# A change to a kernel

A Trainium2 kernel in raw Bass. Each change is traced through the code before it is run; then its result is given, and at the end why.

## The inputs

From the reference program:

~~~python
D_MODEL = 1024
BATCH = 1
SEQ = 512
DEPTH = 1
GRID_W = 64
CTX_LEN = 256
FNET_DIM = 512
FNET_GROUPS = 4
FNET_GROUP_DIM = FNET_DIM // FNET_GROUPS
HG_DIM = 512
HG_HEADS = 4
HG_HEAD_DIM = HG_DIM // HG_HEADS
HG_CHUNK = 16
D_FF = 2816
CONV_K = 3
N_MOD = 6
EPS = 1e-6
OFF_FNET = 0
OFF_Q = OFF_FNET + FNET_DIM
OFF_FF = OFF_Q + HG_DIM
OFF_FB = OFF_FF + HG_DIM
OFF_I = OFF_FB + HG_DIM
OFF_G = OFF_I + HG_DIM
OFF_GA = OFF_G + HG_DIM
OFF_GB = OFF_GA + D_MODEL
IN_DIM = OFF_GB + D_MODEL
DEPTH_2 = 2
N_MIXERS = 2
RET_HEADS = 4
RET_QK_DIM = D_MODEL // RET_HEADS
RET_V_DIM = 2 * D_MODEL // RET_HEADS
RET_CHUNK = 128
DECAY_EXP_FWD = 5.0
DECAY_EXP_BWD = 5.5
ROPE_BASE = 10000.0
CONV_WIDTH = 3
FFN_HIDDEN = -(-8 * D_MODEL // (3 * 256)) * 256
N_RET_LAYERS = (DEPTH_2 + N_MIXERS - 1) // N_MIXERS
N_CONV_LAYERS = DEPTH_2 // N_MIXERS
_drawn_inputs = setup_inputs
def setup_inputs(seed=0):
    out = dict(first_inputs(seed))
    for name, value in second_inputs(seed + 1).items():
        if name != "x":
            out[name + "_2"] = value
    return out
def setup_inputs(seed=0):
    import zlib
    import numpy as np
    out = dict(_drawn_inputs(seed))
    spreads = {}
    factors = {'ctx': 8.0,
     'c_ctx': 8.0,
     'hg_lb': 8.0,
     'hg_onorm_g': 4.394,
     'ffn_conv_b': 8.0,
     'norm_mix_2': 3.888,
     'norm_ffn_2': 6.544,
     'final_norm_2': 2.698}
    for name, (base, spread) in spreads.items():
        noise = np.random.default_rng([zlib.crc32(name.encode()), seed]).standard_normal(out[name].shape)
        drawn = base * np.exp(spread * noise) if base else spread * noise
        out[name] = jnp.asarray(drawn.astype(out[name].dtype))
    for name, factor in factors.items():
        out[name] = (out[name] * factor).astype(out[name].dtype)
    return out
~~~

## The kernel

This version passes the check below. Parts that the changes do not touch are left out, as marked.

~~~python
from contextlib import ExitStack
import numpy as np
import concourse.bass as bass
from concourse import mybir
F32 = mybir.dt.float32
F32R = mybir.dt.float32r
I32 = mybir.dt.int32
ALU = mybir.AluOpType
ACT = mybir.ActivationFunctionType
P = 128
D = 1024
KT = D // P
L, LC = 512, 256
LT, LCT = L // P, LC // P
GRID = 64
ROWS = L // GRID
FF = 2816
HT = FF // P
HEADS = 4
LEVELS = 7
STEPS = LT * (LEVELS + 1) // 8
# ... lines 22 to 48 left out
    COLS[_name] = _at
    _at += _n
N_COLS = _at
KEYS = LT + LCT
# ... lines 53 to 58 stand in the diff
        self.at, self.i, self.per = at, i, per
    def plus(self, n):
        return Block(self.at + n, self.i, self.per)
    def count(self, n=0):
# ... lines 63 to 66 left out
def program(nc, wstream, ada_kn, ada_nk, x_in, ctx1_in, ctx2_in, cols_in, crow_in, ident_in, masks_in,
            dft1_in, dft2_in, rope_in, dec_in, out):
    with ExitStack() as ctx:
        def sem(name):
            return ctx.enter_context(nc.semaphore(name))
# ... lines 72 to 78 left out
        def sb(name, shape, dt=F32, at=None):
            nbytes = 4 * int(np.prod(shape[1:]))
            return nc.alloc_sbuf_tensor_at(name, shape, dt, offset=region(nbytes) if at is None else at)
# ... lines 82 to 85 left out
        KB = 1024
# ... lines 87 to 92 left out
        r_crow = region(12 * KB)
        crow = sb("crow", [P, 3, D], F32, r_crow)
        dec = sb("dec", [P, DEC_N], F32, r_crow + 4 * KB)
# ... lines 96 to 112 left out
        r_scr = region(12 * KB)
# ... lines 114 to 117 left out
        sq = [sb(f"sq{s}", [P, L], F32, r_scr + 2 * KB * s) for s in range(2)]
        std = sb("std", [P, L], F32, r_scr + 4 * KB)
        rstd = sb("rstd", [P, L], F32, r_scr + 6 * KB)
        tnorm = [sb(f"tnorm{s}", [P, L], F32, r_scr + (8 + 2 * s) * KB) for s in range(2)]
        c_sq, c_std, c_rstd = [], [], []
        for n, at in ((1, r_arena + 72 * KB), (2, r_hx + 16 * KB)):
            c_sq.append([sb(f"c{n}_sq{s}", [P, LC], F32, at + KB * s) for s in range(2)])
            c_std.append(sb(f"c{n}_std", [P, LC], F32, at + 2 * KB))
            c_rstd.append(sb(f"c{n}_rstd", [P, LC], F32, at + 3 * KB if n == 1 else r_crow + 4 * KB))
# ... lines 127 to 133 left out
        r_q, r_k, r_f, r_x, r_v = (r_arena + 16 * KB * n for n in range(5))
# ... lines 135 to 139 left out
        v_x = sb("v_x", [P, LT, L], F32, r_v)
        v_c = sb("v_c", [P, LCT, L], F32, r_v + 8 * KB)
        masks = sb("masks", [P, LEVELS, P], I32, r_v + 12 * KB)
        sig = [sb(f"sig{s}", [P, L + LC], F32, r_scr + 3 * KB * s) for s in range(2)]
        tc = [sb("tc0", [P, 2 * HEADS * LC // 2], F32, r_scr + 6 * KB),
              sb("tc1", [P, 2 * HEADS * LC // 4], F32, r_scr + 10 * KB)]
        kd_c = sb("kd_c", [P, 2, HEADS, LCT, P], F32, r_scr)
        s_init = sb("s_init", [P, 2, HEADS, P], F32, r_scr + 8 * KB)
        ksum = [sb(f"ksum{s}", [P, HEADS, P], F32, r_scr + 2 * KB * s) for s in range(2)]
        kd_x = [sb(f"kd_x{s}", [P, HEADS, P], F32, r_scr + (4 + 2 * s) * KB) for s in range(2)]
        level_k = [sb(f"level_k{s}", [P, HEADS * P], F32, r_scr + (4 + 2 * s) * KB) for s in range(2)]
# ... lines 151 to 153 left out
        ttot = sb("ttot", [P, LT, 2 * HEADS])
        ho = sb("ho", [P, LT, 2, HEADS, P], F32, r_f)
        yb_hi = sb("yb_hi", [P, HEADS, L], F32R, r_q)
        yb_lo = sb("yb_lo", [P, HEADS, L], F32R, r_q + 8 * KB)
# ... lines 158 to 164 stand in the diff
        gate_a = [sb(f"gate_a{s}", [P, L], F32, r_scr + 2 * KB * s) for s in range(2)]
        gate_b = [sb(f"gate_b{s}", [P, L], F32, r_scr + (4 + 2 * s) * KB) for s in range(2)]
        mt = [sb(f"mt{s}", [P, L], F32, r_scr + (8 + 2 * s) * KB) for s in range(2)]
        m_hi = sb("m_hi", [P, KT, L], F32R, r_k)
# ... lines 169 to 173 left out
        zpad = [[sb(f"zpad{s}{k}", [P, ROWS + 2, GRID + 2], F32, r_scr + 2656 * (2 * s + k)) for k in range(2)]
                for s in range(2)]
        sw = [sb(f"sw{s}", [P, L], F32, r_scr + 2 * KB * s) for s in range(2)]
# ... lines 177 to 189 left out
        rt = [sb(f"rt{s}", [P, L], F32, r_scr + (8 + 2 * s) * KB) for s in range(2)]
        rsq = [sb(f"rsq{s}", [P, L], F32, r_scr + 2 * KB * s) for s in range(2)]
# ... lines 192 to 201 left out
        bank = [ctx.enter_context(nc.psum_tensor(f"bank{n}", [P, L], F32)) for n in range(8)]
        bx, by = bank[0:2], bank[2:4]
        bn = bank[5]
        bw = bank[6:8]
        rbanks = [by[0], by[1], bx[0], bx[1], bw[0], bw[1]]
        acc = [[bw[0], bank[4]], [bw[1], bn]]
        raw_ready = [sem(f"raw_ready{s}") for s in range(RAW)]
        hi_ready, lo_ready, block_done = sem("hi_ready"), sem("lo_ready"), sem("block_done")
        x_free, y_free = sem("x_free"), sem("y_free")
# ... lines 211 to 214 left out
        cols_landed, crow_landed, ident_landed = sem("cols_landed"), sem("crow_landed"), sem("ident_landed")
        dft1_landed, dft2_landed, masks_landed = sem("dft1_landed"), sem("dft2_landed"), sem("masks_landed")
# ... lines 217 to 226 left out
        gs_ready = sem("gs_ready")
        level_ready, level_mm, chunk_ready = sem("level_ready"), sem("level_mm"), sem("chunk_ready")
        k_gathered = sem("k_gathered")
        k_turned, kd_copied, upd_mm, upd_done = sem("k_turned"), sem("kd_copied"), sem("upd_mm"), sem("upd_done")
# ... lines 231 to 236 stand in the diff
        tap_done, silu_done, hid_f, hid_h = sem("tap_done"), sem("silu_done"), sem("hid_f"), sem("hid_h")
        hid_l = sem("hid_l")
        ctx2_landed, turned2, rope_landed, dec_landed = (
            sem("ctx2_landed"), sem("turned2"), sem("rope_landed"), sem("dec_landed"))
# ... lines 241 to 263 left out
        def split_hi(act, b):
# ... lines 265 to 270 left out
            nc.scalar.activation(w_hi[nb.at % RING][:], w_raw[nb.at % RAW][:], ACT.Copy).then_inc(hi_ready, 1)
        def split_lo(dve, b):
# ... lines 273 to 276 left out
            nc.vector.tensor_tensor(w_lo[nb.at % RING][:], w_raw[nb.at % RAW][:],
                                    w_hi[nb.at % RING][:].bitcast(F32), ALU.subtract).then_inc(lo_ready, 1)
# ... lines 279 to 284 left out
        def ada_reduce(dve, a, row, i=None, per=0, row_c=None):
# ... lines 286 to 303 left out
            nc.vector.tensor_tensor(dst, ada_sum[:, a % 4:a % 4 + 1], bcol, ALU.add).then_inc(ada_cols, 1)
# ... lines 305 to 347 left out
        def norm_lo(dve, nm, src, n, gain, shift, dst_hi, dst_lo):
            dve.wait_ge(nm.rec, nm.once + 1)
            def rest(j):
                dve.wait_ge(nm.scaled, nm.split_tiles + j + 1)
                dve.wait_ge(nm.hi, nm.split_tiles + j + 1)
                nc.vector.scalar_tensor_tensor(out=dst_lo[:, j, :], in0=tnorm[j % 2][:, :n], scalar=shift(j),
                                               in1=dst_hi[:, j, :].bitcast(F32), op0=ALU.add,
                                               op1=ALU.subtract).then_inc(nm.lo, 1)
# ... lines 356 to 372 left out
        def level_step(c0, r, c):
            return (c0 // 2) * 2 * (LEVELS + 1) + 2 * r + c - c0
# ... lines 375 to 390 left out
                t = t_in.rearrange("p (b h) -> p b h", h=2)
                ins = nc.vector.tensor_tensor(t_out, t[:, :, 0], t[:, :, 1], ALU.mult)
            return ins
        def decay_queries(c, t_in, l):
# ... lines 395 to 400 stand in the diff
        JX = {"turn": 0, "gates": 8, "q": 16, "merge": 28, "up": 44, "turn2": 88, "ret": 96, "sw0": 96 + 10 * HEADS}
        JX["cin"] = JX["sw0"] + HT
        JX["sw1"] = JX["cin"] + 16
        JX["end"] = JX["sw1"] + HT
# ... lines 405 to 416 left out
        def head_blocks(i):
            return ((B_RET, JX["ret"], JY["ret"], 0, 0) if i is None else
                    (B_RET + 12, JX["ret"] + 10, JY["ret"] + 8, 4, 8))
        def take_x(pe, job, i=None, per=0):
            if job >= 2:
                pe.wait_ge(x_free, before(job - 1, i, per))
# ... lines 423 to 432 left out
        def _(sp):
            sp.dma_start(cols[:], cols_in).then_inc(cols_landed, 16)
            sp.dma_start(x_tok[:], x_in).then_inc(x_landed, 16)
            sp.dma_start(ident[:], ident_in).then_inc(ident_landed, 16)
            sp.dma_start(ctx_tok[:], ctx1_in).then_inc(ctx_landed, 16)
            for k in range(KT):
                sp.dma_start(ada_w0[:, k, :], ada_kn[k]).then_inc(ada0_in[k], 16)
                if k == KT // 2:
                    for s in range(RAW):
                        sp.dma_start(w_raw[s][:], wstream[s]).then_inc(raw_ready[s], 16)
            for n in range(3):
# ... lines 444 to 449 stand in the diff
                    sp.wait_ge(lo_ready, i * RAW + (s + 1))
                    sp.dma_start(w_raw[s][:], wstream[bass.ds(n, 1)].rearrange("o p n -> (o p) n"))\
                        .then_inc(raw_ready[s], 16)
            for t in range(LT):
                sp.wait_ge(out_copied, 2 * t + 2)
                sp.dma_start(out[t * P:(t + 1) * P, :], out_tok[:, t, :]).then_inc(out_stored, 16)
            sp.wait_ge(out_stored, 16 * LT)
# ... lines 457 to 535 left out
        def _(pe):
# ... lines 537 to 578 left out
            pe.wait_ge(x_free, JX["q"])
# ... lines 580 to 587 left out
            pe.wait_ge(kc_level, LEVELS + 1)
# ... lines 589 to 604 left out
            pe.wait_ge(x_free, JX["q"] + 4)
            step = 0
            for c0 in (0, 2):
                for r in range(LEVELS + 1):
                    for c in (c0, c0 + 1):
                        pe.wait_ge(level_ready, level_step(c0, r, c) + 1)
                        if r >= 1:
                            pe.wait_ge(k_gathered, level_step(c0, r, c) - 2 * (c0 // 2) - 1)
# ... lines 613 to 620 left out
                        ins.then_inc(level_mm, 1)
# ... lines 622 to 631 left out
            pe.wait_ge(x_free, JX["merge"])
            for n, (c, d) in enumerate(UPDATES):
                pe.wait_ge(chunk_ready, c + 1)
# ... lines 635 to 647 left out
            def o_pe(c):
                if c >= 2:
                    pe.wait_ge(osq_ready, c - 1)
                for h in range(HEADS):
                    dst = bw[c % 2][:, h * P:(h + 1) * P]
# ... lines 653 to 661 left out
            def pq_pe(t):
                for gp in range(2):
                    n = 2 * t + gp
                    if n >= 2:
                        pe.wait_ge(pq_ready, n - 1)
                    for g in (2 * gp, 2 * gp + 1):
                        ins = nc.tensor.matmul(by[gp][:, (g % 2) * 2 * P:(g % 2 + 1) * 2 * P],
# ... lines 669 to 674 stand in the diff
            o_pe(3)
            osum_pe(1)
            pq_pe(0)
            osum_pe(2)
            pq_pe(1)
            osum_pe(3)
            pq_pe(2)
            pq_pe(3)
            pe.wait_ge(pq_ready, 2 * LT)
            pe.wait_ge(dft2_landed, 16)
# ... lines 685 to 694 stand in the diff
                    for kind in range(2):
                        b = Block(B_MERGE + 3 * u + kind, i, 12)
                        dst = take_x(pe, JX["merge"] + 2 * u + kind, i, 8)
                        pe.wait_ge(lo_ready, b.count(1))
# ... lines 699 to 704 left out
                    pe.wait_ge(ya_l, HEADS)
                    pe.wait_ge(yb_l, LT)
                    for br, (yh, yl) in enumerate(((ya_hi, ya_lo), (yb_hi, yb_lo))):
# ... lines 708 to 714 left out
            def up_job(i, u):
                return Block(B_UP + u, i, 4), take_x(pe, JX["up"] + u, i, 4)
# ... lines 717 to 722 left out
            def context_pe(job):
                if job == 0:
                    pe.wait_ge(ctx2_landed, 16)
                if job < 4:
                    for j in (2 * job, 2 * job + 1):
                        dst = take_x(pe, JX["turn2"] + j)
# ... lines 729 to 749 left out
            def head_pe(i):
# ... lines 751 to 770 left out
                pe.wait_ge(x_free, before(jx + 2, i, 10))
# ... lines 772 to 775 left out
                pe.wait_ge(x_free, before(jx + 2, i, 10))
# ... lines 777 to 805 left out
                pe.wait_ge(x_free, before(jx + 10, i, 10))
# ... lines 807 to 838 left out
        def swiglu_act(act, w, first_block, jx, jy, ada0_at):
            with act.Fori(0, HT // 2) as i:
                for u in range(2):
# ... lines 842 to 847 left out
                    nc.scalar.activation(sw[u][:], bx[(jx + u) % 2][:], ACT.Silu).then_inc(x_free, 1)
# ... lines 849 to 852 left out
                    nc.scalar.activation(hid_hi[:, bass.ds(i * 2 + u, 1), :].rearrange("p o n -> p (o n)"), sw[u][:],
                                         ACT.Copy).then_inc(sw_h[w], 1)
# ... lines 855 to 879 left out
        def _(act):
# ... lines 881 to 885 left out
            for j in range(KT):
                act.wait_ge(turned, j + 1)
                nc.scalar.activation(res[:, j, :], bx[j % 2][:], ACT.Copy).then_inc(x_free, 1)
            for j in range(KT):
                act.wait_ge(x_free, JX["turn"] + j + 1)
# ... lines 891 to 902 left out
            for n in range(2):
                act.wait_ge(ada0_mm, n + 1)
                nc.scalar.activation(ada_rows[:, n * L:(n + 1) * L], ada_banks[n][:2, :], ACT.Copy).then_inc(ada0_rows, 1)
# ... lines 906 to 914 left out
            for n in range(8):
# ... lines 916 to 922 left out
                nc.scalar.activation(sig[n % 2][:, :L], bx[n % 2][:], ACT.Sigmoid).then_inc(x_free, 1)
                nc.scalar.activation(sig[n % 2][:, L:], by[n % 2][:, :LC], ACT.Sigmoid).then_inc(y_free, 1)
                act.wait_ge(x_free, JX["gates"] + n + 1)
# ... lines 926 to 933 left out
            for t in range(LT + LCT):
                dst = v_x[:, t, :] if t < LT else v_c[:, t - LT, :]
                nc.scalar.activation(dst, six[t][:], ACT.Copy).then_inc(v_ready, 1)
            for n in range(4):
# ... lines 938 to 942 left out
                ins.then_inc(x_free, 1)
            for g in range(4):
                act.wait_ge(kc_turned, g + 1)
                nc.scalar.activation(kd_c[:, g // 2, 2 * (g % 2):2 * (g % 2) + 2, :, :].rearrange("p h t n -> p (h t n)"),
                                     bw[g % 2][:], ACT.Copy).then_inc(kd_ready, 1)
            for d in range(2):
                act.wait_ge(s0_mm, d + 1)
                nc.scalar.activation(s_init[:, d, :, :].rearrange("p h n -> p (h n)"), bank[4 + d][:], ACT.Copy)\
                    .then_inc(s_ready, 1)
            step = 0
            for c0 in (0, 2):
                for r in range(LEVELS + 1):
                    for c in (c0, c0 + 1):
# ... lines 956 to 958 left out
                        if r >= 1:
                            n = level_step(c0, r, c)
                            act.wait_ge(level_ready, n + 1)
                            if r >= 2:
                                act.wait_ge(level_mm, n - 1)
                            nc.scalar.activation(level_k[c % 2][:].rearrange(
                                "p (b h i) -> p b h i", h=2, i=1 << (r - 1)), pair_halves(hk, c, r - 1), ACT.Copy)\
                                .then_inc(k_gathered, 1)
                        if step % STEPS == STEPS - 1:
                            act.wait_ge(block_done, B_FNET + fg + 1)
                            if fg < HEADS:
                                nc.scalar.activation(ut[:, h, :], bx[fg % 2][:], ACT.Copy).then_inc(x_free, 1)
                            else:
                                nc.scalar.activation(gs[:, h, :], bx[fg % 2][:], ACT.Silu).then_inc(x_free, 1)
                        step += 1
            act.wait_ge(x_free, JX["merge"])
            for h in range(HEADS):
                nc.scalar.activation(gs[:, h, :], gs[:, h, :], ACT.Copy, scale=col("onorm", h)).then_inc(gs_ready, 1)
            for n in range(len(UPDATES)):
                act.wait_ge(k_turned, n + 1)
                if n >= 2:
                    act.wait_ge(upd_mm, n - 1)
                nc.scalar.activation(kd_x[n % 2][:].rearrange("p h n -> p (h n)"), bx[n % 2][:], ACT.Copy)\
                    .then_inc(kd_copied, 1)
            for c in range(LT):
                act.wait_ge(o_mm, c + 1)
                nc.scalar.activation(ho[:, c, 0, :, :].rearrange("p h n -> p (h n)"), bw[c % 2][:], ACT.Copy)\
                    .then_inc(o_ready, 1)
                if c >= 2:
                    act.wait_ge(osum_mm, c - 1)
# ... lines 989 to 995 stand in the diff
                    nc.scalar.activation(pq[:, n // 2, 2 * (n % 2):2 * (n % 2) + 2, :].rearrange("p g n -> p (g n)"),
                                         by[n % 2][:], ACT.Copy).then_inc(pq_ready, 1)
                if c == 1:
                    osqrt(act, LT - 1)
                act.wait_ge(yb_f, c + 1)
                nc.scalar.activation(yb_hi[:, :, c * P:(c + 1) * P],
# ... lines 1002 to 1008 stand in the diff
                for u in range(4):
                    for kind in range(2):
                        b = Block(B_MERGE + 3 * u + kind, i, 12)
                        split_hi(act, b)
                        ada_load(act, 9 + 3 * u + kind, i, 12)
                        act.wait_ge(block_done, b.count(1))
                        nc.scalar.activation((gate_a if kind == 0 else gate_b)[u % 2][:], bx[kind][:], ACT.Sigmoid)\
                            .then_inc(x_free, 1)
# ... lines 1017 to 1020 left out
                    nc.scalar.activation(m_hi[:, bass.ds(i * 4 + u, 1), :].rearrange("p o n -> p (o n)"), mt[u % 2][:],
                                         ACT.Copy).then_inc(m_h, 1)
# ... lines 1023 to 1027 left out
            def conv_in(i, s, at):
                for k in range(2):
# ... lines 1030 to 1037 left out
                    nc.scalar.activation(zpad[s][k][:, 1:ROWS + 1, 1:GRID + 1], src, ACT.Copy)
                    nc.scalar.activation(acc[s][k][:], bx[k][:], ACT.Identity, scale=centre, bias=bias).then_inc(x_free, 1)
            def conv_out(i, s, at):
# ... lines 1041 to 1043 left out
                nc.scalar.activation(hidden[s][:], acc[s][1][:], ACT.Copy).then_inc(silu_done, 1)
# ... lines 1045 to 1047 left out
                nc.scalar.activation(dst, hidden[s][:], ACT.Copy).then_inc(hid_h, 1)
# ... lines 1049 to 1058 left out
            def context_act(job):
                if job < 4:
                    for j in (2 * job, 2 * job + 1):
                        act.wait_ge(turned2, j + 1)
                        nc.scalar.activation(ctx2_t[:, j, :], bx[j % 2][:, :LC], ACT.Copy).then_inc(x_free, 1)
                if job == 4:
                    for j in range(KT):
                        act.wait_ge(x_free, JX["turn2"] + j + 1)
# ... lines 1067 to 1080 left out
            def head_act(i):
# ... lines 1082 to 1093 left out
                for n in range(4):
# ... lines 1095 to 1097 left out
                    if n >= 2:
                        act.wait_ge(block_done, b.count(1))
                        nc.scalar.activation(rk_hi[:, n - 2, L:], bx[n % 2][:, :LC], ACT.Copy).then_inc(kc_h, 1)
# ... lines 1101 to 1113 left out
                for t in range(KEYS):
                    nc.scalar.activation(rv_hi[:, t, :], rbanks[t][:], ACT.Copy).then_inc(rv_h, 1)
                for n in range(4):
# ... lines 1117 to 1119 left out
                    if n == 0:
                        for s in range(KEYS):
                            act.wait_ge(y_free, before(jy + oy + 3 + s, i, 16))
                            nc.scalar.activation(rsc_hi[:, s, :], rt[s % 2][:], ACT.Copy).then_inc(sc_h, 1)
                    act.wait_ge(block_done, b.count(1))
                    nc.scalar.activation(rg[:, n, :], bx[n % 2][:], ACT.Silu).then_inc(x_free, 1)
                for e in range(HEADS):
                    act.wait_ge(ro_mm, per_head(i, HEADS, e + 1))
                    nc.scalar.activation(ro[:, e, :], bx[e % 2][:], ACT.Copy).then_inc(ro_done, 1)
                    if e == 3:
                        act.wait_ge(ro_sum, per_head(i, 2, 1))
                    nc.scalar.activation((std if e == 0 else rsq[e % 2])[:], bx[e % 2][:], ACT.Square).then_inc(x_free, 1)
# ... lines 1132 to 1134 left out
                for e in range(HEADS):
                    act.wait_ge(ry_f, per_head(i, HEADS, e + 1))
                    nc.scalar.activation(ry_hi[:, e, :], rt[e % 2][:], ACT.Copy).then_inc(ry_h, 1)
# ... lines 1138 to 1157 left out
            with act.Fori(0, 2) as i:
                for u in range(4):
                    for kind in range(2):
# ... lines 1161 to 1163 left out
                        nc.scalar.activation((cb if kind == 0 else cc)[u % 2][:], bx[kind][:], ACT.Copy)\
                            .then_inc(x_free, 1)
# ... lines 1166 to 1168 left out
                    nc.scalar.activation(cy_hi[:, bass.ds(i * 4 + u, 1), :].rearrange("p o n -> p (o n)"), cacc[u % 2][:],
                                         ACT.Copy).then_inc(cy_h, 1)
# ... lines 1171 to 1182 left out
        def swiglu_dve(dve, w, first_block, jy, ada_at):
            with dve.Fori(0, HT // 2) as i:
                for u in range(2):
# ... lines 1186 to 1193 left out
                    dve.wait_ge(x_free, before((JX["sw0"] if w == 0 else JX["sw1"]) + u + 1, i, 2))
# ... lines 1195 to 1198 left out
                    nc.vector.tensor_tensor(hid_lo[:, hs, :].rearrange("p o n -> p (o n)"), sw[u][:],
                                            hid_hi[:, hs, :].rearrange("p o n -> p (o n)").bitcast(F32),
                                            ALU.subtract).then_inc(sw_l[w], 1)
# ... lines 1202 to 1220 left out
        def square_dve(dve, first_block, job0, gate, nm):
            for j in range(KT):
                split_lo(dve, Block(first_block + j))
                dve.wait_ge(block_done, first_block + j + 1)
                nc.vector.scalar_tensor_tensor(out=res[:, j, :], in0=by[(job0 + j) % 2][:], scalar=gate(j),
                                               in1=res[:, j, :], op0=ALU.mult, op1=ALU.add).then_inc(y_free, 1)
                add_square(dve, nm, j - 1)
        def ybrest(dve, c):
            dve.wait_ge(yb_f, c + 1)
            dve.wait_ge(yb_h, c + 1)
            nc.vector.tensor_tensor(yb_lo[:, :, c * P:(c + 1) * P], yt[c % 2][:].rearrange("p (h n) -> p h n", h=HEADS),
                                    yb_hi[:, :, c * P:(c + 1) * P].bitcast(F32), ALU.subtract).then_inc(yb_l, 1)
        @block.vector
        def _(dve):
# ... lines 1235 to 1238 left out
            nc.vector.tensor_tensor(oml[:], col("lb0", 0, 4), col("lb1", 0, 4), ALU.subtract).then_inc(lb_ready, 1)
# ... lines 1240 to 1249 left out
            nc.vector.tensor_scalar(oml[:], lb[:], -1.0, 1.0, ALU.mult, ALU.add).then_inc(lb_ready, 1)
# ... lines 1251 to 1256 left out
            nc.vector.tensor_tensor(ada0[:], bw[0][:, :32].rearrange("p (a v) -> p a v", v=2),
                                    col("ada_b", 0, 16).rearrange("p (a o) -> p a o", o=1).to_broadcast([P, 16, 2]),
                                    ALU.add).then_inc(ada0_ready, 1)
            dve.wait_ge(ada0_ready, 1)
            for v in range(2):
                nc.vector.scalar_tensor_tensor(out=mod_a[:, v, :], in0=ada0[:, 8:16, v], scalar=1.0,
                                               in1=col("norm1", 0, 8), op0=ALU.add, op1=ALU.mult).then_inc(mod_ready, 1)
# ... lines 1264 to 1268 left out
            for n in range(8):
# ... lines 1270 to 1277 left out
                nc.vector.tensor_scalar(kc[:, d, h, :], fc[:, 1 - d, h, :], -1.0, 1.0, ALU.mult, ALU.add)\
# ... lines 1279 to 1282 left out
            for l in range(LEVELS + 1):
# ... lines 1284 to 1286 left out
                t_out = tc[l % 2][:, :2 * HEADS * LC >> (l + 1)] if l < LEVELS else None
# ... lines 1288 to 1290 left out
            dve.wait_ge(x_free, JX["q"] + 4)
# ... lines 1292 to 1295 left out
            for c0 in (0, 2):
                for c in (c0, c0 + 1):
                    nc.vector.tensor_tensor(ksum[c % 2][:], hk[:, c, 0, :, :], hk[:, c, 1, :, :], ALU.add)\
                        .then_inc(level_ready, 1)
                for r in range(LEVELS + 1):
                    for c in (c0, c0 + 1):
# ... lines 1302 to 1304 left out
                        dve.wait_ge(level_mm, at)
                        src = bw[c % 2][:].rearrange("p (h n) -> p h n", h=HEADS)
# ... lines 1307 to 1313 left out
                        dve.wait_ge(level_ready, level_step(c0, r, c) + 1)
                        nc.vector.copy_predicated(att[c][:], masks[:, l:l + 1, :].to_broadcast([P, HEADS, P]), src)
                        t_in = (hf[:, c].rearrange("p d h n -> p (d h n)") if l == 0
                                else tx[c % 2][(l - 1) % 2][:, :2 * HEADS * P >> l])
                        t_out = tx[c % 2][l % 2][:, :2 * HEADS * P >> (l + 1)] if l < LEVELS - 1 else ttot[:, c, :]
                        decay_queries(c, t_in, l)
                        ins = decay_keys(hk[:, c], t_in, l, t_out)
# ... lines 1321 to 1327 stand in the diff
                old = (S_ENTER_F if d == 0 else S_ENTER_B)[c]
                new = S_ENTER_F[c + 1] if d == 0 else S_ENTER_B[c - 1]
                for h in range(HEADS):
                    ins = nc.vector.scalar_tensor_tensor(out=new[:, h, :], in0=old[:, h, :],
                                                         scalar=ttot[:, c, HEADS * (1 - d) + h:HEADS * (1 - d) + h + 1],
                                                         in1=by[n % 2][:, h * P:(h + 1) * P], op0=ALU.mult, op1=ALU.add)
# ... lines 1334 to 1345 left out
                dve.wait_ge(on_ready, c + 1)
                nc.vector.tensor_tensor(y3, y3, gs[:, :, c * P:(c + 1) * P], ALU.mult).then_inc(yb_f, 1)
                if c >= 1:
                    ybrest(dve, c - 1)
# ... lines 1350 to 1357 stand in the diff
                        split_lo(dve, Block(B_MERGE + 3 * u + kind, i, 12))
                        ada_reduce(dve, 8 + 3 * u + kind, ROW_C, i, 12)
                    dve.wait_ge(block_done, Block(B_MERGE + 3 * u + 2, i, 12).count(1))
                    dve.wait_ge(x_free, before(JX["merge"] + 2 * u + 2, i, 8))
# ... lines 1362 to 1364 left out
                    nc.vector.tensor_tensor(mt[u % 2][:], gate_a[u % 2][:], gate_b[u % 2][:], ALU.add).then_inc(m_f, 1)
# ... lines 1366 to 1368 left out
                    nc.vector.tensor_tensor(m_lo[:, ms, :].rearrange("p o n -> p (o n)"), mt[u % 2][:],
                                            m_hi[:, ms, :].rearrange("p o n -> p (o n)").bitcast(F32),
                                            ALU.subtract).then_inc(m_l, 1)
            dve.wait_ge(ada_cols, 32)
            def modulation(at, gain_at, count, v=0, src=None):
                s = ada if src is None else src
                nc.vector.scalar_tensor_tensor(out=mod_a[:, v, :], in0=s[:, at:at + 8], scalar=1.0,
                                               in1=cols[:, gain_at:gain_at + 8], op0=ALU.add,
# ... lines 1377 to 1384 left out
            with dve.Fori(0, HT // 2) as i:
                for s in range(2):
                    dve.wait_ge(x_free, before(JX["up"] + 2 * s + 2, i, 4))
                    for n, (k, t) in enumerate(TAPS):
# ... lines 1389 to 1392 left out
                        nc.vector.scalar_tensor_tensor(
                            out=grid, in0=zpad[s][k][:, t // 3:t // 3 + ROWS, t % 3:t % 3 + GRID],
                            scalar=cols[:, bass.ds(cw, 1)], in1=grid, op0=ALU.mult, op1=ALU.add).then_inc(tap_done, 1)
# ... lines 1396 to 1437 left out
            def head_dve(i):
                b0, jx, jy, ob, oy = head_blocks(i)
                a0 = 48 if i is None else 56
                def rotated_lo(n):
                    dve.wait_ge(rot_h, per_head(i, 4, n + 1))
                    hi, lo = (t[:, n % 2, :L] for t in ((rq_hi, rq_lo) if n < 2 else (rk_hi, rk_lo)))
                    nc.vector.tensor_tensor(lo, rot[n % 2][:], hi.bitcast(F32), ALU.subtract).then_inc(rot_l, 1)
                def rotate(n):
                    src, ht = (by if n < 2 else bw)[n % 2][:].rearrange("p (r c) -> p r c", r=ROWS), n % 2
                    own, other = (t[:].rearrange("p (r c) -> p r c", r=ROWS) for t in rt)
                    if ht == 0:
                        cos, sin = (rope[:, at:at + ROWS].rearrange("p (r o) -> p r o", o=1).to_broadcast([P, ROWS, GRID])
                                    for at in (0, ROWS))
                    else:
                        cos, sin = (rope[:, at:at + GRID].rearrange("p (o c) -> p o c", o=1).to_broadcast([P, ROWS, GRID])
# ... lines 1453 to 1463 left out
                    nc.vector.tensor_tensor(rot[n % 2][:], rt[0][:], rt[1][:], ALU.add).then_inc(rot_f, 1)
                    dve.wait_ge(rot_f, per_head(i, 4, n + 1))
                for n in range(4):
# ... lines 1467 to 1470 left out
                    if n >= 2:
                        dve.wait_ge(kc_h, per_head(i, 2, n - 1))
                        nc.vector.tensor_tensor(rk_lo[:, n - 2, L:], bx[n % 2][:, :LC],
                                                rk_hi[:, n - 2, L:].bitcast(F32), ALU.subtract).then_inc(x_free, 1)
# ... lines 1475 to 1520 left out
                for e in (1, 2):
                    dve.wait_ge(x_free, before(jx + 7 + e, i, 10))
                    if e == 2:
                        dve.wait_ge(ro_sum, per_head(i, 2, 1))
                    nc.vector.tensor_tensor(std[:], std[:], rsq[e % 2][:], ALU.add).then_inc(ro_sum, 1)
# ... lines 1526 to 1531 left out
                dve.wait_ge(x_free, before(jx + 6, i, 10))
# ... lines 1533 to 1567 left out
            with dve.Fori(0, 2) as i:
                for u in range(4):
# ... lines 1570 to 1573 left out
                    dve.wait_ge(x_free, before(JX["cin"] + 2 * u + 2, i, 8))
# ... lines 1575 to 1591 left out
                    nc.vector.tensor_tensor(cy_lo[:, ms, :].rearrange("p o n -> p (o n)"), cacc[s][:],
                                            cy_hi[:, ms, :].rearrange("p o n -> p (o n)").bitcast(F32),
                                            ALU.subtract).then_inc(cy_l, 1)
# ... lines 1595 to 1605 left out
        def _(pool):
# ... lines 1607 to 1611 left out
            def split(i, u):
                nb = Block(B_UP + u + AHEAD, i, 4)
                pool.wait_ge(hi_ready, nb.count(1))
                nc.gpsimd.tensor_tensor(w_lo[nb.at % RING][:], w_raw[nb.at % RAW][:],
                                        w_hi[nb.at % RING][:].bitcast(F32), ALU.subtract).then_inc(lo_ready, 1)
# ... lines 1617 to 1619 left out
            def hidden_lo(i, s, at):
# ... lines 1621 to 1625 left out
                nc.gpsimd.tensor_tensor(lo, hidden[s][:], hi.bitcast(F32), ALU.subtract).then_inc(hid_l, 1)
# ... lines 1627 to 1639 left out
def stream_blocks(inputs):
# ... lines 1641 to 1654 left out
    wab = np.concatenate([tiles(inputs["w_a"][0]), tiles(inputs["w_b"][0])], 2)
    merge = np.stack([tiles(gate_a), tiles(gate_b), wab], 1).reshape(-1, P, KT, P)
    up = inputs["ffn_up"][0]
# ... lines 1658 to 1660 left out
    outs = [tiles(w_o[h * L:(h + 1) * L]).reshape(4, 2, P, HEADS, P).transpose(0, 2, 1, 3, 4) for h in range(HEADS)]
# ... lines 1662 to 1667 left out
    cin = np.stack([tiles(c_in[:, n * D:(n + 1) * D]) for n in range(3)], 1).reshape(-1, P, KT, P)
# ... lines 1669 to 1673 left out
    return np.concatenate([p.reshape(-1, P, BLK) for p in parts])
def small_columns(inputs):
    def col(v):
        return v.reshape(-1, P).T
    conv = inputs["ffn_conv_w"][0].reshape(9, 2, HT, P)
    conv = np.concatenate([conv, inputs["ffn_conv_b"][0].reshape(1, 2, HT, P)])
    conv = conv.transpose(3, 2, 1, 0).reshape(P, HT * 20)
    sconv = inputs["conv_w_2"][0].reshape(3, KT, P).transpose(2, 1, 0).reshape(P, 24)
    parts = [col(inputs["c"][0]), col(inputs["c_ctx"]), col(inputs["norm1_g"][0]), col(inputs["norm2_g"][0]),
             col(inputs["final_g"]), col(inputs["hg_lb"][0]), col(inputs["hg_lb"][1]), col(inputs["hg_onorm_g"][0]),
             conv, col(inputs["ada_b"][0]), col(inputs["ada_b_2"][0]), col(inputs["ada_b_2"][1]),
             col(inputs["norm_mix_2"].reshape(-1)), col(inputs["norm_ffn_2"].reshape(-1)),
             col(inputs["final_norm_2"]), sconv]
    return np.concatenate(parts, 1)
def constants():
    f64 = np.float64
    n = np.arange(P)
    top = n[:, None] ^ n[None, :]
    masks = np.stack([(top >> l) == 1 for l in range(LEVELS)], 1).astype(np.int32)
    a1 = 2 * np.pi * ((n[:, None] * n[None, :]) % P) / P
# ... lines 1694 to 1700 stand in the diff
    for pos in (np.arange(ROWS), np.arange(GRID)):
        ang = (freqs[:, None] * pos[None, :].astype(np.float32)).astype(f64)
        rope += [np.concatenate([np.cos(ang)] * 2), np.concatenate([np.sin(ang), -np.sin(ang)])]
    rope = np.concatenate(rope, 1)
    dec = np.zeros((HEADS, P, DEC_N))
    scale = 256.0 ** -0.5
    for h in range(HEADS):
        gf, gb = 1 - 2.0 ** (-5.0 - h), 1 - 2.0 ** (-5.5 - h)
        d = np.arange(DEC_W)[None, :] - (LT - 1) * P - n[:, None]
        dec[h, :, :DEC_W] = scale * (np.where(d >= 0, gf ** np.maximum(d, 0), 0) + np.where(d <= 0, gb ** np.maximum(-d, 0), 0))
# ... lines 1711 to 1713 left out
    f32 = lambda a: np.ascontiguousarray(a, dtype=np.float32)
    return {"ident": f32(np.eye(P)), "masks": masks, "dft1": f32(dft1), "dft2": f32(dft2), "rope": f32(rope), "dec": f32(dec)}
def kernel(**inputs):
    import concourse.bacc as bacc
    from concourse.bass_utils import run_bass_kernel_spmd
    inputs = {k: np.asarray(v) for k, v in inputs.items()}
    ada_w = [inputs["ada_w"][0], inputs["ada_w_2"][0], inputs["ada_w_2"][1]]
    arrays = {
        "wstream": stream_blocks(inputs),
        "ada_kn": ada_w[0][:, :2 * D].reshape(KT, P, 2 * D),
        "ada_nk": np.concatenate([ada_w[0].T[2 * D:], ada_w[1].T, ada_w[2].T]).reshape(128, P, D),
        "x": inputs["x"][0].reshape(LT, P, D).transpose(1, 0, 2),
        "ctx1": inputs["ctx"][0].reshape(LCT, P, D).transpose(1, 0, 2),
        "ctx2": inputs["ctx_2"][0].reshape(LCT, P, D).transpose(1, 0, 2),
        "cols": small_columns(inputs),
        "crow": np.stack([inputs["c_2"][0], inputs["c"][0], inputs["c_ctx_2"]]),
        **constants(),
    }
    arrays = {k: np.ascontiguousarray(v) for k, v in arrays.items()}
# ... lines 1733 to 1736 left out
    program(nc, aps["wstream"], aps["ada_kn"], aps["ada_nk"], aps["x"], aps["ctx1"], aps["ctx2"], aps["cols"],
            aps["crow"], aps["ident"], aps["masks"], aps["dft1"], aps["dft2"], aps["rope"], aps["dec"], out)
    r = run_bass_kernel_spmd(nc, [{"in_" + k: v for k, v in arrays.items()}], core_ids=[0])
    return r.results[0]["out_x"].reshape(1, L, D)
~~~

## The check

Each version is built for the chip and then run in the instruction-level simulator with its race detector on. The run must end, and the outputs must be finite and agree with the reference within bounds. A version can fail by a data race, a semaphore race, a deadlock, NaN or inf, wrong values, a read of memory that it has not written, or a refusal by the build. The simulator fills memory that was never written with NaN and refuses most reads of bytes that still belong to an earlier tile.

## Change 1, to the kernel above

~~~diff
--- before.py
+++ after.py
@@ -53,6 +53,9 @@
 DEC_W = L + (LT - 1) * P
 DEC_N = DEC_W + LCT * L
 ROW_C2, ROW_C, ROW_CTX2 = range(3)
+FOLDED = [(0, 0, 0, 1), (0, 1, 0, 1), (1, 0, 1, 1), (1, 1, 1, 1),
+          (2, 0, 2, 2), (2, 1, 2, 2), (3, 0, 2, 2), (3, 1, 2, 2)]
+FOLDED_TABLE = [0, 1, 2, 3, 4, 6, 8, 10]
 TAPS = [(k, t) for t in range(9) if t != 4 for k in range(2)]
 class Block:
     def __init__(self, at, i=None, per=0):
@@ -158,7 +161,8 @@
         ut = sb("ut", [P, HEADS, L], F32, r_hc)
         gs = sb("gs", [P, HEADS, L], F32, r_hc + 8 * KB)
         pq = sb("pq", [P, LT, HEADS, 2 * P], F32, r_k)
-        dft2 = sb("dft2", [P, 2, LT, L], F32, r_v)
+        dft2 = sb("dft2", [P, 12, P], F32, r_crow + 4 * KB)
+        fold = [sb(f"fold{s}", [P, HEADS, P], F32, r_scr + 2 * KB * s) for s in range(2)]
         ya_hi = sb("ya_hi", [P, HEADS, L], F32R, r_x)
         ya_lo = sb("ya_lo", [P, HEADS, L], F32R, r_x + 8 * KB)
         yt = [sb(f"yt{s}", [P, L], F32, r_scr + (8 + 2 * s) * KB) for s in range(2)]
@@ -231,6 +235,7 @@
         o_mm, o_ready, osq_ready, osum_mm, ostd, orstd, on_ready, yb_f, yb_h, yb_l = (
             sem("o_mm"), sem("o_ready"), sem("osq_ready"), sem("osum_mm"), sem("ostd"), sem("orstd"),
             sem("on_ready"), sem("yb_f"), sem("yb_h"), sem("yb_l"))
+        folded = sem("folded")
         pq_mm, pq_ready, ya_mm, ya_f, ya_h, ya_l = (
             sem("pq_mm"), sem("pq_ready"), sem("ya_mm"), sem("ya_f"), sem("ya_h"), sem("ya_l"))
         m_f, m_h, m_l = sem("m_f"), sem("m_h"), sem("m_l")
@@ -395,6 +400,10 @@
             bwd, fwd = (hq[:, c, d].rearrange("p h n -> p (h n)") for d in range(2))
             nc.vector.tensor_tensor(halves(fwd, l, True), halves(fwd, l, True), half_decay(t_in, 1, l, False), ALU.mult)
             nc.vector.tensor_tensor(halves(bwd, l, False), halves(bwd, l, False), half_decay(t_in, 0, l, True), ALU.mult)
+        def in_order(y, g):
+            return y[:, g, :].rearrange("p (n b a) -> p a b n", a=2, b=2)
+        def by_phase(b):
+            return b[:].rearrange("p (a b n) -> p a b n", a=2, b=2)
         S_ENTER_F = [s_init[:, 0]] + [hk[:, c, 0] for c in range(LT - 1)]
         S_ENTER_B = [hk[:, c + 1, 1] for c in range(LT - 1)] + [s_init[:, 1]]
         UPDATES = [(0, 0), (LT - 1, 1), (1, 0), (LT - 2, 1), (2, 0), (LT - 3, 1)]
@@ -444,6 +453,7 @@
                 sp.dma_start(crow[:, n, :], crow_in[n:n + 1, :].to_broadcast([P, D])).then_inc(crow_landed, 16)
             sp.dma_start(dft1[:], dft1_in).then_inc(dft1_landed, 16)
             sp.dma_start(masks[:], masks_in).then_inc(masks_landed, 16)
+            sp.dma_start(dft2[:], dft2_in).then_inc(dft2_landed, 16)
             with sp.Fori(0, N_BLOCKS // RAW - 1) as i:
                 for s in range(RAW):
                     n = i * RAW + (s + RAW)
@@ -669,6 +679,7 @@
                                                ut[:, g, t * P:(t + 1) * P], dft1[:], start=True, stop=True)
                     ins.then_inc(pq_mm, 1)
             pe.wait_ge(dft1_landed, 16)
+            pe.wait_ge(folded, 6)
             for c in range(3):
                 o_pe(c)
             osum_pe(0)
@@ -685,10 +696,10 @@
             for g in range(HEADS):
                 if g >= 2:
                     pe.wait_ge(ya_l, g - 1)
-                for cs in range(2):
-                    for t in range(LT):
-                        ins = nc.tensor.matmul(bw[g % 2][:], pq[:, t, g, cs * P:(cs + 1) * P], dft2[:, cs, t, :],
-                                               start=(cs == 0 and t == 0), stop=(cs == 1 and t == LT - 1))
+                for n, (t, cs, at, width) in enumerate(FOLDED):
+                    ins = nc.tensor.matmul(bw[g % 2][:, at * P:(at + width) * P], pq[:, t, g, cs * P:(cs + 1) * P],
+                                           dft2[:, FOLDED_TABLE[n]:FOLDED_TABLE[n] + width, :].rearrange("p w n -> p (w n)"),
+                                           start=n == 0, stop=n == len(FOLDED) - 1, skip_group_check=True)
                 ins.then_inc(ya_mm, 1)
             with pe.Fori(0, 2) as i:
                 for u in range(4):
@@ -989,7 +1000,6 @@
                 nc.scalar.activation(sq[c % 2][:], bw[c % 2][:], ACT.Square).then_inc(osq_ready, 1)
                 if c >= 1:
                     osqrt(act, c - 1)
-            act.dma_start(dft2[:], dft2_in).then_inc(dft2_landed, 16)
             for c in range(LT):
                 for n in (2 * c, 2 * c + 1):
                     act.wait_ge(pq_mm, n + 1)
@@ -1002,7 +1012,7 @@
                                      yt[c % 2][:].rearrange("p (h n) -> p h n", h=HEADS), ACT.Copy).then_inc(yb_h, 1)
             for g in range(HEADS):
                 act.wait_ge(ya_mm, g + 1)
-                nc.scalar.activation(ya_hi[:, g, :], bw[g % 2][:], ACT.Copy).then_inc(ya_h, 1)
+                nc.scalar.activation(in_order(ya_hi, g), by_phase(bw[g % 2]), ACT.Copy).then_inc(ya_h, 1)
             act.wait_ge(yb_l, LT)
             act.wait_ge(ya_l, HEADS)
             with act.Fori(0, 2) as i:
@@ -1321,7 +1331,26 @@
                         ins.then_inc(chunk_ready if l == LEVELS - 1 else level_ready, 1)
             dve.wait_ge(s_ready, 2)
             dve.wait_ge(chunk_ready, LT)
+            quarter = [ut[:, :, c * P:(c + 1) * P] for c in range(LT)]
+            dve.wait_ge(x_free, JX["q"] + 8)
+            dve.wait_ge(level_mm, 2 * LT * (LEVELS + 1) // 2)
+            def fold_step(n):
+                q = quarter
+                if n == 0:
+                    nc.vector.tensor_tensor(fold[0][:], q[0], q[2], ALU.add).then_inc(folded, 1)
+                elif n == 1:
+                    nc.vector.tensor_tensor(fold[1][:], q[1], q[3], ALU.add).then_inc(folded, 1)
+                elif n == 2:
+                    nc.vector.tensor_tensor(q[2], q[0], q[2], ALU.subtract).then_inc(folded, 1)
+                elif n == 3:
+                    nc.vector.tensor_tensor(q[3], q[1], q[3], ALU.subtract).then_inc(folded, 1)
+                elif n == 4:
+                    dve.wait_ge(folded, 4)
+                    nc.vector.tensor_tensor(q[0], fold[0][:], fold[1][:], ALU.add).then_inc(folded, 1)
+                else:
+                    nc.vector.tensor_tensor(q[1], fold[0][:], fold[1][:], ALU.subtract).then_inc(folded, 1)
             for n, (c, d) in enumerate(UPDATES):
+                fold_step(n)
                 dve.wait_ge(upd_mm, n + 1)
                 if n >= 2:
                     dve.wait_ge(upd_done, n - 1)
@@ -1350,8 +1379,8 @@
             ybrest(dve, LT - 1)
             for g in range(HEADS):
                 dve.wait_ge(ya_h, g + 1)
-                nc.vector.tensor_tensor(ya_lo[:, g, :], bw[g % 2][:], ya_hi[:, g, :].bitcast(F32), ALU.subtract)\
-                    .then_inc(ya_l, 1)
+                nc.vector.tensor_tensor(in_order(ya_lo, g), by_phase(bw[g % 2]), in_order(ya_hi, g).bitcast(F32),
+                                        ALU.subtract).then_inc(ya_l, 1)
             with dve.Fori(0, 2) as i:
                 for u in range(4):
                     for kind in range(3):
@@ -1694,7 +1723,10 @@
     dft1 = np.concatenate([np.cos(a1), np.sin(a1)], 1) / np.sqrt(f64(P * L))
     t = np.arange(L)
     a2 = 2 * np.pi * ((t[:, None] * t[None, :]) % L) / L
-    dft2 = np.stack([np.cos(a2), -np.sin(a2)]).reshape(2, LT, P, L).transpose(2, 0, 1, 3)
+    phases = [a2[:P, k2::LT] for k2 in range(LT)]
+    c0, c1, c2, c3 = (np.cos(a) for a in phases)
+    s0, s1, s2, s3 = (np.sin(a) for a in phases)
+    dft2 = np.stack([c0, -s0, c2, -s2, c1, c3, -s1, -s3, -s1, s3, -c1, c3], 1)
     half = 64
     freqs = (np.float32(10000.0) ** (-np.arange(half, dtype=np.float32) / np.float32(half))).astype(np.float32)
     rope = []
~~~

### Trace

**Step 1. The hunks in order.**
- Constants: `FOLDED` (eight tuples) and `FOLDED_TABLE`.
- Buffers: `dft2` goes from `[P, 2, LT, L]` at `r_v` to `[P, 12, P]` at `r_crow + 4 * KB`. `fold[0..1]`, 2 KB each, sit at `r_scr` + 0 and + 2 KB.
- New semaphore `folded`.
- New views `in_order` and `by_phase`.
- SP queue: the `dft2` DMA follows `masks`. The ACT-queue DMA is removed.
- PE: `pe.wait_ge(folded, 6)`. The `ya` matmuls go from eight full-bank ones to eight of 128 or 256 columns in `bw[g % 2]`.
- ACT and DVE: `ya_hi` and `ya_lo` are written through the permuting views.
- DVE: six fold operations on `ut` and `fold`, mixed into the `UPDATES` loop.
- Host: `dft2` becomes twelve 128×128 tables.

**Step 2. Are the tables and folding the same transform?** Token t + 128j at output k adds a phase of jkπ/2. Phase k2 = 0 needs x0+x1+x2+x3, which is `q[0] = fold[0] + fold[1]`. Phase k2 = 2 needs x0−x1+x2−x3, which is `q[1]`. For k2 = 1, quarter x1−x3 takes cos(a+π/2) = −s1 on the cosine half and −sin(a+π/2) = −c1 on the sine half. For k2 = 3 these are s3 and +c3.

The table order is c0, −s0, c2, −s2, (c1,c3), (−s1,−s3), (−s1,s3), (−c1,c3). `FOLDED_TABLE` starts at 0,1,2,3,4,6,8,10 with widths 1,1,1,1,2,2,2,2, so the last slice is 10:12 of 12. Signs and indices agree.

**Step 3. Does the output order agree?** Bank blocks 0,1,2,3 hold k2 = 0,2,1,3. `by_phase` numbers blocks 2a+b, and `in_order` sends (a,b,n) to 4n+2b+a. Block 1 (a=0,b=1) goes to phase 2, and block 2 (a=1,b=0) to phase 1. These match, and each view is partition plus dims 2, 2, 128 with the partition in dim 0.

**Step 4. Does one `start` suffice for four column blocks?** Only n = 0 has `start`. The Trainium skill's PSUM page says a `first_mm` matmul clears the bits of the whole 2 KiB bank in its quadrants, and that later matmuls overwrite where a bit is clear. At n = 0 columns 0:128 are written; n = 1 adds. At n = 2 columns 128:256 are clear and are overwritten. At n = 4 columns 256:512 are overwritten, and n = 5..7 add. The accumulation is right. Whether the builder accepts `skip_group_check` rests on its name alone.

**Step 5. Are the fold operations ordered?** `ut` comes from four ACT copies at x jobs 20 to 23, so `dve.wait_ge(x_free, JX["q"] + 8)` waits for 24. `fold` lies on `ksum`; `level_mm` totals 2·8·2 = 32, and the wait is 2·4·8//2 = 32, so the level matmuls are complete.

Steps n = 0..3 read the old quarters, and n = 2, 3 overwrite quarters 2 and 3 in place. n = 4 waits for `folded` 4 before reading `fold` and overwriting `q[0]`; n = 5 follows that wait. PE reads `ut` after `folded` 6. `sq` reuses the `fold` bytes through `o_mm`, issued by PE after that wait.

Is there a cycle? `fold_step(5)` comes after the wait for `upd_mm` 5 and before the one for 6. PE's wait on `folded` follows its whole update loop. No cycle shows.

**Step 6. Who else owns the bytes of the new `dft2`?** `dft2` is 12·128·4 = 6144 bytes, so it covers `r_crow` + 4 KB to + 10 KB. `crow` is `sb("crow", [P, 3, D], F32, r_crow)`, with rows of 4 KB: row 0 at 0 to 4, row 1 (`ROW_C`) at 4 to 8, row 2 (`ROW_CTX2`) at 8 to 12. All of row 1 and the first half of row 2 are under `dft2`.

SP issues, in its prologue:
- n = 1: `sp.dma_start(crow[:, n, :], ...)` writes 4 to 8 KB;
- n = 2 writes 8 to 12 KB;
- then `dft1` and `masks`;
- then `sp.dma_start(dft2[:], dft2_in)` writes 4 to 10 KB.

No wait stands between them; the `lo_ready` waits come later. The skill's DMA page says two DMAs through the same engine or queue are not ordered in their writes, and that only the completion semaphore orders them. Row 1 and row 2 therefore race with `dft2`.

**Step 7. Could row 1 be dead by then?** The DVE merge loop calls `ada_reduce(dve, 8 + 3 * u + kind, ROW_C, i, 12)`. That loop comes after the `ya_lo` work, hence after PE has consumed `dft2`. The body of `ada_reduce` is left out, but the row passed is `ROW_C`, and the host puts `inputs["c"][0]` there. Nothing printed reloads row 1. Even if queue order were credited to the DMAs, `dft2` is unordered with readers released by `crow_landed`, and the merge would take cosine tables for the conditioning row.

`dec` shares the offset, but the passing code reuses it in the later heads stage. Moving `dft2` to the SP prologue removes any such delay; the deleted ACT DMA stood behind `o_mm` waits.

**Step 8. Remaining places.** `pe.wait_ge(dft2_landed, 16)` keeps one producer of 16. With `r_v` no longer rewritten by `dft2`, `masks` and `v_x` are only safer. `ya_hi` and `ya_lo` keep their counts of four.

**Step 9. Forecast.** The arithmetic, PSUM accumulation and fold ordering hold. The fault is the placement: unordered DMA writes to `r_crow` + 4..10 KB, with `crow` row 1 still wanted in the merge. The overlap is present on every schedule, so the race detector should report it before any output is compared. On a chip wrong values would follow. Expected: a data race on the `crow`/`dft2` bytes.

Verdict before the run: it fails with a data race (chance of passing: 4 in 100).

### Result

The version failed with a data race.

~~~text
RaceCondition: Single-core race (core 0)
WRITE(dft2_144) without proper synchronization with prior op WRITE(crow_66) that updates crow_landed to 32, but this WRITE only waited on crow_landed >= 0. Both are SDMA packets (numbered per (queue, engine) ring, over the whole run, in the order their producers registered them): prior is packets on HWDGE queue of SP (qSPDynamicHW) engines 0,1,2,3,4,5,6,7,8,9,10,11,12,13,14,15 (#15 on engine 0); current is packets on HWDGE queue of SP (qSPDynamicHW) engines 0,1,2,3,4,5,6,7,8,9,10,11,12,13,14,15 (#19 on engine 0): same ring (engine 0), but no packet from #15 up to (not including) #19 carries DM [cut]
Prior Instruction I-218 :  SP DMACopy out=[dt.float32@crow_66_set+1024:[[3072, 128], [1, 1024]]] in=[dt.float32@in_crow_set+1024:[[0, 128], [1, 1024]]] queue=qSPDynamicHW mode=Copy oob_is_err=True cce_op=AluOpType.bypass single_packet=False ant_dge_precooked=True  update:S[crow_landed]+=16
Current Instruction I-222 :  SP DMACopy out=[dt.float32@dft2_144_set:[[1536, 128], [1, 1536]]] in=[dt.float32@in_dft2_set:[[1536, 128], [1, 1536]]] queue=qSPDynamicHW mode=Copy oob_is_err=True cce_op=AluOpType.bypass single_packet=False ant_dge_precooked=True  update:S[dft2_landed]+=16
~~~

## Trying a fix

Step 6 found it: I-218 (#15, `crow_66` plus 1024, row 1) and I-222 (#19, `dft2_144`) write shared bytes, the latter having waited on `crow_landed` >= 0 only. The message's end is cut. Step 7's merge still needs row 1, so waiting is not enough: `dft2` needs `r_v` and its ACT DMA.

~~~diff
--- before.py
+++ after.py
@@ -162,5 +162,5 @@
         gs = sb("gs", [P, HEADS, L], F32, r_hc + 8 * KB)
         pq = sb("pq", [P, LT, HEADS, 2 * P], F32, r_k)
-        dft2 = sb("dft2", [P, 12, P], F32, r_crow + 4 * KB)
+        dft2 = sb("dft2", [P, 12, P], F32, r_v)
         fold = [sb(f"fold{s}", [P, HEADS, P], F32, r_scr + 2 * KB * s) for s in range(2)]
         ya_hi = sb("ya_hi", [P, HEADS, L], F32R, r_x)
@@ -454,5 +454,4 @@
             sp.dma_start(dft1[:], dft1_in).then_inc(dft1_landed, 16)
             sp.dma_start(masks[:], masks_in).then_inc(masks_landed, 16)
-            sp.dma_start(dft2[:], dft2_in).then_inc(dft2_landed, 16)
             with sp.Fori(0, N_BLOCKS // RAW - 1) as i:
                 for s in range(RAW):
@@ -1001,4 +1000,5 @@
                 if c >= 1:
                     osqrt(act, c - 1)
+            act.dma_start(dft2[:], dft2_in).then_inc(dft2_landed, 16)
             for c in range(LT):
                 for n in (2 * c, 2 * c + 1):
~~~

The 6 KB table lies inside the 16 KB that the passing version used at `r_v`, over `v_x`, and its DMA again follows all four `o_mm` waits. `dft2_landed` still gets one 16, and PE reaches its wait after the work that ACT needs. No space is added. The remaining risk is a fault hidden by the first one, in the fold's in-place writes or the single-start accumulation; both recount as correct, so passing is likely. Chance of passing: 86 in 100.

The patched version passed the check.

The run bears out that the `r_v` home ends the overlap with `crow`, that the ACT-queue load is ordered well enough there, and that the check finds no second fault; the patched version was not run on a chip. The patch cures the fault. It keeps the folding and gives up the place of `dft2` in `r_crow` and its load in the SP prologue. That the merge still needs row 1, that PE's wait is reached in time, and that the `o_mm` waits cover the last reads of the bytes at `r_v`, rested on left-out lines; for the last of these the passing version had the same DMA behind the same waits. The row 2 overlap ends with the same move.

## Why change 1 failed

The deciding rule is on the DMA page of the Trainium skill: a write after an earlier write is not ordered by sharing an engine or queue; only the completion semaphore orders the two. Before the change the tables lay in another region, away from `crow`, and their DMA stood behind the `o_mm` waits.

A chip would be harmed: whichever write lands first, the tables or conditioning row 1, which `ada_reduce(dve, 8 + 3 * u + kind, ROW_C, i, 12)` names later, is overwritten (not run).

The trace in hindsight. Step 6 decided it, and its bytes, its overlap and its missing wait hold. The row 2 pair is not in the printed part of the message, though the same rule covers it.

Step 7 rests on the left-out body of `ada_reduce`, and the use of row 1 in the merge was read from the argument `ROW_C` only. Step 4 left `skip_group_check` to its name, and Step 5 rested on left-out PE lines for the cycle question; the patched version keeps these lines, so the check accepts the folding, the single `start` and the order of the waits.

To carry over. When a buffer that a DMA loads is moved onto bytes of another, list every DMA that writes those bytes and find the completion-semaphore wait, direct or through another engine, that orders them; sharing one issuing queue does not order their writes. Then find the last reader of the old bytes, since a wait between the writes does not keep data that is still needed.
